# A change to a kernel

A Trainium2 kernel in raw Bass. Each change is traced through the code before it is run; then its result is given, and at the end why.

## The inputs

From the reference program:

~~~python
D_MODEL = 1024
BATCH = 1
SEQ = 1024
DEPTH = 1
DEC_BATCH = 8
DEC_SEQ = 8
PAST_LEN = 2048
PAGE_SIZE = 128
ATTN_HEADS = 8
HEAD_DIM = 64
ATTN_WIDTH = ATTN_HEADS * HEAD_DIM
N_KV_HEADS = 2
KV_GROUP = ATTN_HEADS // N_KV_HEADS
IDX_HEADS = 8
IDX_DIM = 64
INDEX_TOPK = 256
ROPE_THETA = 500000.0
Q_BLOCK = 128
CONV_CH = D_MODEL - ATTN_WIDTH
CONV_WIDTH = 31
D_FF = 4 * D_MODEL
RMS_EPS = 1e-6
LN_EPS = 1e-5
IN_SIZES = (ATTN_WIDTH, N_KV_HEADS * HEAD_DIM, N_KV_HEADS * HEAD_DIM,
            IDX_HEADS * IDX_DIM, IDX_DIM, IDX_HEADS, CONV_CH, CONV_CH)
D_IN = sum(IN_SIZES)
kernel_name = 'hymba_conformer_dsa_decoder_step'
_drawn_inputs = setup_inputs
def setup_inputs(seed: int = 0) -> dict:
    key = jax.random.key(seed)
    ks = jax.random.split(key, 24)
    n_pages = PAST_LEN // PAGE_SIZE
    n_used = DEC_BATCH * n_pages
    n_pool = n_used + n_used // 4
    nrm = jax.random.normal
    f32 = jnp.float32
    page_table = jax.random.permutation(ks[0], n_pool)[:n_used].reshape(DEC_BATCH, n_pages).astype(jnp.int32)
    return {
        'x_prompt': nrm(ks[1], (BATCH, SEQ, D_MODEL), f32),
        'x_sample': nrm(ks[2], (DEC_BATCH, DEC_SEQ, D_MODEL), f32),
        'cache_k': nrm(ks[3], (DEPTH, n_pool, PAGE_SIZE, N_KV_HEADS, HEAD_DIM), f32),
        'cache_v': nrm(ks[4], (DEPTH, n_pool, PAGE_SIZE, N_KV_HEADS, HEAD_DIM), f32),
        'cache_idx_k': nrm(ks[5], (DEPTH, n_pool, PAGE_SIZE, IDX_DIM), f32),
        'state_conv': 0.5 * nrm(ks[6], (DEPTH, DEC_BATCH, CONV_WIDTH - 1, CONV_CH), f32),
        'page_table': page_table,
        'norm_mix_pre': 1.0 + 0.05 * nrm(ks[7], (DEPTH, D_MODEL), f32),
        'w_in': nrm(ks[8], (DEPTH, D_MODEL, D_IN), f32) * D_MODEL ** -0.5,
        'conv_dw_w': nrm(ks[9], (DEPTH, CONV_WIDTH, CONV_CH), f32) * CONV_WIDTH ** -0.5,
        'conv_dw_b': 0.02 * nrm(ks[10], (DEPTH, CONV_CH), f32),
        'conv_ln_g': 1.0 + 0.05 * nrm(ks[11], (DEPTH, CONV_CH), f32),
        'conv_ln_b': 0.02 * nrm(ks[12], (DEPTH, CONV_CH), f32),
        'w_out': nrm(ks[13], (DEPTH, ATTN_WIDTH + CONV_CH, D_MODEL), f32) * (ATTN_WIDTH + CONV_CH) ** -0.5,
        'norm_mix_post': 1.0 + 0.05 * nrm(ks[14], (DEPTH, D_MODEL), f32),
        'norm_mlp_pre': 1.0 + 0.05 * nrm(ks[15], (DEPTH, D_MODEL), f32),
        'w_up': nrm(ks[16], (DEPTH, D_MODEL, D_FF), f32) * D_MODEL ** -0.5,
        'w_down': nrm(ks[17], (DEPTH, D_FF, D_MODEL), f32) * D_FF ** -0.5,
        'norm_mlp_post': 1.0 + 0.05 * nrm(ks[18], (DEPTH, D_MODEL), f32),
    }
def setup_inputs(seed=0):
    import zlib
    import numpy as np
    out = dict(_drawn_inputs(seed))
    spreads = {}
    factors = {'conv_ln_b': 3.777}
    for name, (base, spread) in spreads.items():
        noise = np.random.default_rng([zlib.crc32(name.encode()), seed]).standard_normal(out[name].shape)
        drawn = base * np.exp(spread * noise) if base else spread * noise
        out[name] = __import__('jax').numpy.asarray(drawn.astype(out[name].dtype))
    for name, factor in factors.items():
        out[name] = (out[name] * factor).astype(out[name].dtype)
    return out
~~~

## The kernel

This version passes the check below. Parts that the changes do not touch are left out, as marked.

~~~python
from contextlib import ExitStack
import numpy as np
import concourse.bass as bass
from concourse import mybir
F32 = mybir.dt.float32
BF16 = mybir.dt.bfloat16
U32 = mybir.dt.uint32
I32 = mybir.dt.int32
ALU = mybir.AluOpType
ACT = mybir.ActivationFunctionType
AX_X = mybir.AxisListType.X
P = 128
D = 1024
KC = D // P
SEQ = 1024
NB = 8
NT = 8
T = SEQ + NB * NT
RT = SEQ // P + 1
PAST = 2048
PAGE = 128
NPG = PAST // PAGE
RUN = PAST // P
KEYS = PAST + NT
HD = 64
NH = 8
NKV = 2
GRP = NH // NKV
TOPK = 256
CCH = 512
CC = CCH // P
CW = 31
HIST = CW - 1
# ... lines 34 to 41 left out
GRP_COLS = (512, HD + 2 * P + NH, 512)
GRP_OFF = (0, 512, 512 + GRP_COLS[1])
# ... lines 44 to 46 left out
TCH = ((0, 384), (384, 384), (768, T - 768))
# ... lines 48 to 58 left out
MK_OFF = [P * (i * (i + 1) // 2) for i in range(SEQ // P)]
# ... lines 60 to 67 stand in the diff
        ps = whole.enter_context(nc.psum_tensor("ps", [P, 8, 512], F32))
        bank = [ps[:, i, :] for i in range(8)]
        def sb_in(stack, name, shape, dt=F32):
            return stack.enter_context(nc.sbuf_tensor(name, shape, dt))
        def sem(name):
            return whole.enter_context(nc.semaphore(name))
        m = {}
        m["identf"] = sb_in(whole, "identf", [P, P])
        m["identb"] = sb_in(whole, "identb", [P, P], BF16)
        m["moT"] = sb_in(whole, "moT", [P, KC, T])
# ... lines 78 to 84 stand in the diff
            with ExitStack() as indexer:
                m["qi_even"] = sb_in(indexer, "qi_even", [P, NH // 2, T], F32R)
                m["qi_odd"] = sb_in(indexer, "qi_odd", [P, NH // 2, T], F32R)
                m["kiH"] = sb_in(indexer, "kiH", [P, T], F32R)
# ... lines 89 to 102 stand in the diff
                m["wring"] = sb_in(st, "wring", [P, 2, KC, 512])
# ... lines 104 to 111 left out
def phase_project(nc, st, sem, sb_in, ps, bank, m, a, out):
    identf, hT, wring, gvec, neghalf = m["identf"], m["hT"], m["wring"], m["gvec"], m["neghalf"]
# ... lines 114 to 148 left out
    s_w = [sem(f"p_w{i}") for i in range(2)]
# ... lines 150 to 153 left out
    s_tr = sem("p_tr")
    s_te = sem("p_te")
    s_z = sem("p_z")
    s_ze = sem("p_ze")
# ... lines 158 to 165 left out
    s_zero = sem("p_zero")
# ... lines 167 to 170 left out
    s_s = sem("p_s")
# ... lines 172 to 202 left out
    with nc.Block() as block:
# ... lines 204 to 438 left out
        def _(dve):
# ... lines 440 to 449 left out
            def take_t(u):
# ... lines 451 to 471 left out
                elif g == 1:
                    nc.vector.tensor_copy(kiH[0:HD, cols], src[0:HD, 0, :])
                    nc.vector.tensor_copy(kiH[HD:P, cols], src[0:HD, 0, :])
                    if i == RT - 1:
                        rows = src[0:HD, 0, :].rearrange("p (r b t) -> p r b t", b=2, t=NT)
# ... lines 477 to 501 left out
            for k, (i, h) in enumerate(steps):
# ... lines 503 to 506 left out
                if h == 0:
                    nc.vector.tensor_scalar(o, relus[:, k % 2, 0:n], w, None, ALU.mult).then_inc(s_acc, 1)
                else:
                    dve.wait_ge(s_acc, k)
                    nc.vector.scalar_tensor_tensor(out=o, in0=relus[:, k % 2, 0:n], scalar=w, in1=o,
                                                   op0=ALU.mult, op1=ALU.add).then_inc(s_acc, 1)
# ... lines 513 to 517 left out
            for c, (s, n) in enumerate(key_chunks(KEYS)):
                dve.wait_ge(s_sw, NPAIR * (c + 1))
                if s < PAST:
                    nc.vector.tensor_copy(scoresS[:, s:s + n], bank[c % 2][0:NB * NT, 0:n]).then_inc(s_se, 1)
# ... lines 522 to 556 stand in the diff
    cs = sb_in(st, "csq", [P, 2, RT, HALF])
# ... lines 558 to 578 left out
    s_w = [sem(f"s_w{i}") for i in range(3)]
# ... lines 580 to 587 stand in the diff
    s_cand = sem("s_cand")
# ... lines 589 to 593 left out
    s_tr = sem("s_tr")
    s_te = sem("s_te")
    s_tq = sem("s_tq")
    s_tqe = sem("s_tqe")
    s_z = sem("s_z")
    s_ze = sem("s_ze")
    s_ro = sem("s_ro")
    s_rot = sem("s_rot")
    s_u = sem("s_u")
    s_g = sem("s_g")
    s_um = sem("s_um")
    s_un = sem("s_un")
# ... lines 606 to 612 left out
    def shaped(j, x, s):
        x = x[0:sets[j][0], s]
        return x.rearrange("n (p r) -> n p r", r=RUN) if j == NSET - 1 and s.start == 0 else x
    CONSTS = 6
    BITS = 31
    uunits = [(n, c) for c in range(CC) for n in range(len(TCH))]
    behind = {}
# ... lines 620 to 627 stand in the diff
        def _(sp):
            wr = a["w_rows"].rearrange("(k p) n -> p k n", p=P)
            wu = a["w_u"].rearrange("(k p) n -> p k n", p=P)
            sp.dma_start(wring[:, 0, :, :], wu[:, :, 0:512]).then_inc(s_w[0], 16)
            for name, dst in (("bits", bits), ("allones", allones), ("start", start), ("goal", goal),
                              ("causal", causal), ("cs", cs)):
# ... lines 634 to 652 stand in the diff
            for q, (n, c) in enumerate(uunits):
# ... lines 654 to 669 stand in the diff
                x1, x2 = zz[:, :, 0:HALF], zz[:, :, HALF:ROT]
                cos = cs[0:n, 0, i, :].unsqueeze(1).broadcast_to([n, NH, HALF])
                sin = cs[0:n, 1, i, :].unsqueeze(1).broadcast_to([n, NH, HALF])
                t = [rt[0:n, i % 2, k, :].rearrange("p (h d) -> p h d", d=HALF) for k in range(4)]
                pool.wait_ge(s_ze, i + 1)
                if i >= 2:
                    pool.wait_ge(s_rot, i - 1)
                nc.gpsimd.tensor_tensor(t[0], x1, cos, ALU.mult).then_inc(s_ro, 1)
                nc.gpsimd.tensor_tensor(t[1], x2, sin, ALU.mult).then_inc(s_ro, 1)
                nc.gpsimd.tensor_tensor(t[2], x2, cos, ALU.mult).then_inc(s_ro, 1)
                nc.gpsimd.tensor_tensor(t[3], x1, sin, ALU.mult).then_inc(s_ro, 1)
                pool.wait_ge(s_ro, 5 * i + 4)
# ... lines 682 to 708 stand in the diff
                nc.scalar.activation(m["qT"][:, :, i * P:i * P + n],
                                     bank[i % 2].rearrange("p (c t) -> p c t", c=4)[:, :, 0:n], ACT.Copy,
                                     scale=SCALE).then_inc(s_tqe, 1)
            def take_q(i):
                n = rows_of(i)
                act.wait_ge(s_z, i + 1)
                if i >= 3:
                    act.wait_ge(s_tq, i - 2)
                nc.scalar.copy(z[0:n, i % 3, :], bank[2 + i % 6][0:n, 0:QC]).then_inc(s_ze, 1)
            def take_u(q):
                n, c = uunits[q]
                t0, w = TCH[n]
                wp = min(w, SEQ - t0)
                b0 = 2 + 2 * (q % 3)
                act.wait_ge(s_u, q + 1)
# ... lines 724 to 733 stand in the diff
                    n, sc, mk = sets[j]
# ... lines 735 to 737 left out
                if it == HIST_BIT:
# ... lines 739 to 744 left out
            act.wait_ge(s_tr, HEV + 1)
            nc.scalar.copy(tail[0:HIST, 0, :], bank[0][0:HIST, :]).then_inc(s_te, 1)
            act.wait_ge(s_tr, HEV + 2)
            nc.scalar.copy(tail[0:SROWS, 1, :], bank[1][0:SROWS, :]).then_inc(s_te, 1)
            for it in sorted(behind):
                if it >= BITS:
                    for q in behind[it]:
                        take_u(q)
            taken = [i for it, i in q_behind.items() if it < BITS]
            for i in range(RT + 3):
                if i < RT and i not in taken:
# ... lines 756 to 765 stand in the diff
                pe.wait_ge(s_h, 16)
                for e in range(HEV):
                    r = NB // HEV * HIST
# ... lines 769 to 772 left out
            def turn_q(i):
                n = rows_of(i)
                pe.wait_ge(s_rot, i + 1)
                if i >= 2:
                    pe.wait_ge(s_tqe, i - 1)
                for c in range(GRP):
                    last = nc.tensor.transpose(bank[i % 2][:, c * P:c * P + n], z[0:n, i % 3, c * P:(c + 1) * P],
                                               identf[0:n, 0:n])
                last.then_inc(s_tq, 1)
            for q, (n, c) in enumerate(uunits):
                t0, w = TCH[n]
                pe.wait_ge(s_w[c // 2], 16)
                if q >= 3:
                    pe.wait_ge(s_g, q - 2)
# ... lines 787 to 791 left out
                last.then_inc(s_u, 1)
                if q == 1:
                    turn_history()
            def turn_new_rows():
# ... lines 796 to 802 stand in the diff
                last.then_inc(s_tr, 1)
            pe.wait_ge(s_w[2], 16)
            for i in range(RT):
                n = rows_of(i)
                if i >= 6:
                    pe.wait_ge(s_ze, i - 5)
                else:
                    pe.wait_ge(s_g, len(uunits) - 2 + i // 2)
# ... lines 811 to 813 left out
                last.then_inc(s_z, 1)
                if i == 5:
                    turn_new_rows()
                    pe.wait_ge(s_te, HEV + 2)
                    turn_q(0)
# ... lines 819 to 826 stand in the diff
            for i in range(SEQ // P):
# ... lines 828 to 832 left out
            nc.vector.memset(flip[:].bitcast(F32), 0.0).then_inc(s_init, 1)
# ... lines 834 to 840 stand in the diff
                    n, sc, mk = sets[j]
                    last = nc.vector.tensor_scalar(mk, sc, against[0:n, j:j + 1].bitcast(F32), None, op, ALU.add,
# ... lines 843 to 848 left out
            dve.wait_ge(s_keep, 1)
# ... lines 850 to 865 stand in the diff
                dve.wait_ge(s_keep, 2 * it + 2)
                nc.vector.tensor_tensor(keep[:], keepf[:], bit, ALU.mult).then_inc(s_keep, 1)
                dve.wait_ge(s_keep, 2 * it + 3)
# ... lines 869 to 897 left out
            dve.wait_ge(s_cnt, counted[0])
# ... lines 899 to 904 stand in the diff
                if q >= 2:
                    dve.wait_ge(s_tadd, q - 1)
                for s, _, src in tie_parts(j):
                    last = nc.vector.tensor_scalar(shaped(j, tie[q % 2], s), src, thr[0:n, j:j + 1], None, ALU.is_equal)
# ... lines 909 to 913 left out
                nc.vector.scalar_tensor_tensor(out=tie[q % 2][0:n, 0:w], in0=order[0:n, 0:w], scalar=need[0:n, j:j + 1],
                                               in1=tie[q % 2][0:n, 0:w], op0=ALU.is_le, op1=ALU.mult).then_inc(s_t, 1)
                dve.wait_ge(s_t, 3 * q + 4)
                for s, dst, _ in tie_parts(j):
# ... lines 918 to 924 stand in the diff
    NPAIR = NB // 2
    NBLK = SEQ // P
# ... lines 927 to 932 left out
    vpage0 = sb_in(st, "vpage0", [P, 2, RUN * P])
# ... lines 934 to 936 left out
    probS = sb_in(st, "probS", [P, KEYS])
    late = sb_in(st, "late", [P, 2 * NKV * SEQ])
# ... lines 939 to 943 left out
    with ExitStack() as prompt:
        qS = sb_in(prompt, "qS", [P, 2, NKV, GRP, P], F32R)
# ... lines 946 to 952 stand in the diff
    NST = (NPG + 1) * P
# ... lines 954 to 961 stand in the diff
    s_vn = sem("a_vn")
    s_z = sem("a_z")
    s_bq = sem("a_bq")
    s_kp = [sem(f"a_kp{i}") for i in range(2)]
    s_vp = [sem(f"a_vp{i}") for i in range(2)]
    s_s = sem("a_s")
# ... lines 968 to 987 left out
    s_sn = sem("a_sn")
# ... lines 989 to 996 stand in the diff
    s_var = sem("a_var")
    s_ve = sem("a_ve")
    s_rs = sem("a_rs")
    s_dg = sem("a_dg")
# ... lines 1001 to 1005 left out
    NHD = len(heads)
# ... lines 1007 to 1019 left out
    with nc.Block() as block:
# ... lines 1021 to 1026 left out
        def _(pool):
            def load(cache, dst, b, s):
                pool.indirect_dma_start(out=dst, out_offset=None,
                                        in_=cache.rearrange("a (q r) c -> (a q) (r c)", r=RUN),
                                        in_offset=bass.IndirectOffsetOnAxis(ap=page_row[:, b:b + 1], axis=0)
                                        ).then_inc(s, 16)
            for kv in range(NKV):
                nc.gpsimd.memset(kL[(1 - kv) * HD:(2 - kv) * HD, kv, :].bitcast(F32), 0.0).then_inc(s_kz, 1)
            pool.wait_ge(s_kz, NKV)
# ... lines 1036 to 1043 stand in the diff
                r = rows_of(tiles[-1])
                if r < P:
                    nc.gpsimd.tensor_tensor(lnv[0:r, 1, tiles[-1]:tiles[-1] + 1], lnv[0:r, 0, tiles[-1]:tiles[-1] + 1],
                                            neghalf[0:r, :], ALU.pow)
                    tiles = tiles[:-1]
                cols = slice(tiles[0], tiles[-1] + 1)
                nc.gpsimd.tensor_tensor(lnv[:, 1, cols], lnv[:, 0, cols], neghalf[:].broadcast_to([P, len(tiles)]),
                                        ALU.pow).then_inc(s_rs, 1)
            def load_keys(pr):
# ... lines 1053 to 1071 stand in the diff
                    pool.wait_ge(s_so, k)
                    for b in (2 * k + 2, 2 * k + 3):
                        load(a["cache_v"], vpage[(k + 1) % 2][:, b % 2, :], b, s_vp[(k + 1) % 2])
# ... lines 1075 to 1079 left out
        def _(act):
            def take_turn(e):
                j, b0, nb = turns[e]
# ... lines 1083 to 1092 left out
            def query_high(r):
# ... lines 1094 to 1096 left out
                for kv in range(NKV):
                    rows = slice(kv * HD, (kv + 1) * HD)
# ... lines 1099 to 1130 left out
            def squares(n):
                t0, w = TCH[n]
# ... lines 1133 to 1135 left out
                nc.scalar.activation(sq[:, :, 0:w], conv[:, :, t0:t0 + w], ACT.Square).then_inc(s_sq, 1)
            def swish(n):
                t0, w = TCH[n]
                act.wait_ge(s_nm, n + 1)
                for c in range(CC):
# ... lines 1141 to 1145 left out
                    nc.scalar.activation(gate[:, q % CC, 0:w], y, ACT.Sigmoid, scale=g, bias=b)
                    nc.scalar.activation(y, y, ACT.Identity, scale=g, bias=b).then_inc(s_y, 1)
            def exponentials(k):
                act.wait_ge(s_sm, k + 1)
# ... lines 1150 to 1156 stand in the diff
            act.wait_ge(s_t, len(turns))
# ... lines 1158 to 1173 left out
        def _(pe):
# ... lines 1175 to 1187 left out
            def turn(j):
                pe.wait_ge(s_p, j + 1)
                for e in head_turns[j]:
                    _, b0, nb = turns[e]
# ... lines 1192 to 1270 left out
            def pair_values(pr):
                pe.wait_ge(s_se, SP_TURNS * (pr + 1))
                pe.wait_ge(s_vp[pr % 2], 16 * 2 * (pr // 2 + 1))
# ... lines 1274 to 1282 left out
                last.then_inc(s_so, 1)
# ... lines 1284 to 1291 stand in the diff
                for c in range(CC):
                    last = nc.tensor.matmul(ln_wide[:, 0:w], ones[:], conv[:, c, t0:t0 + w],
# ... lines 1294 to 1304 left out
            def spread_sigma(n):
                pe.wait_ge(s_dg, n + 1)
# ... lines 1307 to 1321 left out
            for k in range(NPAIR):
# ... lines 1323 to 1333 left out
                nc.tensor.transpose(bank[7][:, P:2 * P], aoS[:, k % 2, :], identf[:]).then_inc(s_sa, 1)
                if k + 2 < NPAIR:
                    turn_pages(k + 2, 1)
                if k >= 1:
                    pe.wait_ge(s_sf, 2 * (k + 1))
# ... lines 1339 to 1345 stand in the diff
            def place(r):
# ... lines 1347 to 1349 left out
                nc.vector.tensor_tensor(moT[:, 0:GRP, i * P:(i + 1) * P],
                                        bank[6 + r % 2].rearrange("p (g t) -> p g t", t=P),
                                        rwide[:].rearrange("p (g t) -> p g t", t=P), ALU.mult).then_inc(s_am, 1)
            def query_low(r):
                i = heads[r * NH][0]
                for kv in range(NKV):
                    rows, low = slice(kv * HD, (kv + 1) * HD), slice((1 - kv) * HD, (2 - kv) * HD)
                    dve.wait_ge(s_qh, NKV * r + kv + 1)
                    nc.vector.tensor_tensor(qS[low, r % 2, kv, :, :], qT[rows, :, i * P:(i + 1) * P],
                                            qS[rows, r % 2, kv, :, :], ALU.subtract).then_inc(s_ql, 1)
            dve.wait_ge(s_kz, NKV)
            query_low(0)
            for kv in range(NKV):
                rows = slice(kv * HD, (kv + 1) * HD)
                dve.wait_ge(s_kh, 2 * kv + 1)
                nc.vector.tensor_tensor(kL[rows, kv, :], kT[rows, 0:SEQ], kH[rows, kv, :],
                                        ALU.subtract).then_inc(s_kl, 1)
            for j in range(NHD + 6):
                if j < NHD:
                    i, g, kv = heads[j]
                    n = P * (i + 1)
                    dve.wait_ge(s_s, j + 1)
                    if j >= 4:
                        dve.wait_ge(s_p, j - 3)
                    nc.vector.tensor_reduce(mx[:, j % 4:j % 4 + 1],
                                            ps[:, 2 * (j % 2):2 * (j % 2) + 2, :].rearrange("p b n -> p (b n)")[:, 0:n],
# ... lines 1376 to 1382 stand in the diff
                    place(j // NH - 1)
            dve.wait_ge(s_z, 1)
            for kv in range(NKV):
                rows = slice(kv * HD, (kv + 1) * HD)
                nc.vector.tensor_copy(bq[rows, :, kv, :, :].rearrange("p b g t -> p g b t"),
                                      qT[rows, :, SEQ:T].rearrange("p g (b t) -> p g b t", t=NT)).then_inc(s_bq, 1)
            def normalise(n):
                t0, w = TCH[n]
                dve.wait_ge(s_bc, n + 1)
                nc.vector.tensor_tensor(conv[:, :, t0:t0 + w], conv[:, :, t0:t0 + w],
                                        ln_wide[:, 0:w].unsqueeze(1).broadcast_to([P, CC, w]),
                                        ALU.mult).then_inc(s_nm, 1)
            def centre(n):
                t0, w = TCH[n]
# ... lines 1397 to 1411 left out
            def on_diagonal(n):
# ... lines 1413 to 1419 left out
                last.then_inc(s_dg, 1)
            def swish_product(n):
                t0, w = TCH[n]
                for c in range(CC):
                    q = n * CC + c
                    dve.wait_ge(s_y, q + 1)
                    y = conv[:, c, t0:t0 + w]
                    nc.vector.tensor_tensor(y, y, gate[:, q % CC, 0:w], ALU.mult).then_inc(s_done, 1)
            def maximum(k):
                dve.wait_ge(s_ss, k + 1)
# ... lines 1430 to 1436 stand in the diff
                    dve.wait_ge(s_st, e + 1)
                    if q == 0 and k >= 1:
                        dve.wait_ge(s_so, k)
                    if e == 0:
                        dve.wait_ge(s_o, NHD // NKV)
# ... lines 1442 to 1459 left out
                for kv in range(NKV):
                    rows = slice(kv * HD, (kv + 1) * HD)
                    src = bank[7][rows, P:2 * P].rearrange("p (b k g t) -> p b k g t", b=2, k=NKV, g=GRP)
                    dst = moT[rows, 0:GRP, SEQ + 2 * k * NT:SEQ + 2 * (k + 1) * NT].rearrange(
# ... lines 1464 to 1470 left out
def phase_out_mlp(nc, st, sem, sb_in, ps, bank, m, a, out):
    identf, moT, gvec, neghalf = m["identf"], m["moT"], m["gvec"], m["neghalf"]
# ... lines 1473 to 1475 left out
    NTC = len(TCH)
    xhi = sb_in(st, "xhi", [P, KC, T], F32R)
    xlo = sb_in(st, "xlo", [P, KC, T], F32R)
# ... lines 1479 to 1497 left out
    s_g = sem("o_g")
# ... lines 1499 to 1502 left out
    s_mhi = sem("o_mhi")
# ... lines 1504 to 1534 left out
    UPS, DNS = FG * NTC, KC * NTC
# ... lines 1536 to 1541 stand in the diff
    def groups(eng, body):
# ... lines 1543 to 1553 left out
    with nc.Block() as block:
        @block.sync
        def _(sp):
            def load(n, par, src, w):
                if not (isinstance(n, int) and n < 2):
                    sp.wait_ge(s_wlo, n - 1)
                sp.dma_start(wraw[:, par, :].rearrange("p (k n) -> p k n", n=w), src).then_inc(s_raw[par], 16)
            wo = a["w_out"].rearrange("(k p) n -> p k n", p=P)
            up = a["w_up"].rearrange("(k p) n -> p k n", p=P)
# ... lines 1563 to 1586 left out
        def _(pool):
# ... lines 1588 to 1604 left out
            for s in range(RT + 1):
# ... lines 1606 to 1609 left out
                if s < RT:
# ... lines 1611 to 1613 left out
                    nc.gpsimd.tensor_tensor(x2[0:r, s, :], x2[0:r, s, :], y[0:r, s % 2, :], ALU.add).then_inc(s_x2, 1)
# ... lines 1615 to 1622 left out
        def _(act):
            def high(g, j, slot_of):
                before = j // 2 if g is None else (KC + j) // 2 + g * (UPG // 2)
                act.wait_ge(s_raw[j % 2], (before + 1) * 16)
                if slot_of:
# ... lines 1628 to 1634 stand in the diff
                high(None, n + 1, (None, n - 1) if n >= 1 else None)
                for c, (t0, w) in enumerate(TCH):
# ... lines 1637 to 1640 left out
                    nc.scalar.copy(acc[:, n, t0:t0 + w], bank[b % NBK][:, 0:w]).then_inc(s_oe, 1)
# ... lines 1642 to 1695 left out
        def _(pe):
# ... lines 1697 to 1739 left out
            def body(g, first, last_):
                for j in range(UPG):
# ... lines 1742 to 1747 left out
                    for q, c in outs:
                        t0, w = TCH[c]
# ... lines 1750 to 1775 left out
        @block.vector
# ... lines 1777 to 1783 stand in the diff
                if s < RT:
# ... lines 1785 to 1788 left out
                    nc.vector.scalar_tensor_tensor(out=y[0:r, s % 2, :], in0=both(s)[0:r, :],
                                                   scalar=stat[0:r, 0, 2, s:s + 1], in1=gpost[0:r, :], op0=ALU.mult,
                                                   op1=ALU.mult).then_inc(s_n, 1)
# ... lines 1792 to 1812 left out
            def body(g, first, last):
# ... lines 1814 to 1821 left out
                for b in range(DNS):
                    t0, w = TCH[b % NTC]
                    dve.wait_ge(s_dn, g * DNS + b + 1)
                    src, dst = bank[(UPS + b) % NBK][:, 0:w], acc[:, b // NTC, t0:t0 + w]
# ... lines 1826 to 1885 left out
    q, k, v, qi, ki, wi, ua, ub = np.split(w_in, np.cumsum([512, P, P, 512, HD, NH, CCH])[:7], axis=1)
# ... lines 1887 to 1924 left out
~~~

## The check

Each version is built for the chip and then run in the instruction-level simulator with its race detector on. The run must end, and the outputs must be finite and agree with the reference within bounds. A version can fail by a data race, a semaphore race, a deadlock, NaN or inf, wrong values, a read of memory that it has not written, or a refusal by the build. The simulator fills memory that was never written with NaN and refuses most reads of bytes that still belong to an earlier tile. The race detector takes semaphore waits and drains, with what follows from them, as order. Queue order serves between TensorE's matmuls and transposes, except in the row-tile case below; on another engine it does not order a compute instruction's write after an earlier compute instruction's read, whatever the distance. It also counts as data races, when nothing orders them, two engines on one PSUM bank and 32-partition quadrant, reads included; two matmuls from different row tiles of one tiling mode into one bank and quadrant; and two Pool instructions in which different Q7 cores both read or both write the same 16 partitions, the cores being counted from each operand's start partition. A wait on an engine's compute instruction covers its earlier compute instructions. Most reads of SBUF or PSUM bytes last written under another tensor's name are refused, padding included.

## Change 1, to the kernel above

~~~diff
--- before.py
+++ after.py
@@ -60,8 +60,16 @@
 MK_COLS = P * (SEQ // P) * (SEQ // P + 1) // 2
 ACT_SETS = (2, 5, 6)
 SIDE_PACE = 2.0
-DVE_CC = CC - 1
-CONV_PROMPT = (0, 0, 0, 0, 1, 1, 1, 2)
+PH = 8
+CG = P // PH
+NCG = CC * PH
+XP = (HIST + 2 + SEQ) // PH
+XS = (HIST + 2 + NT) // PH
+XT = XP + NB * XS
+XRUN = XT - XS + 1
+XO = T // PH
+STEPS = 5
+CONV_BANK = 3
 NSET = len(SEL_BLOCKS) + 1
 def build(nc, a, out):
     with ExitStack() as whole:
@@ -78,7 +86,6 @@
         m["gvec"] = sb_in(whole, "gvec", [P, 2 * KC + CC * 3])
         m["page_row"] = sb_in(whole, "page_row", [P, NB], I32)
         m["page_rep"] = sb_in(whole, "page_rep", [P, 2 * NB], I32)
-        m["dw"] = sb_in(whole, "dw", [P, CC, CW])
         m["neghalf"] = sb_in(whole, "neghalf", [P, 1])
         with ExitStack() as qkv:
             F32R = mybir.dt.float32r
@@ -89,14 +96,12 @@
                 m["kiL"] = sb_in(indexer, "kiL", [P, T], F32R)
             m["qT"] = sb_in(qkv, "qT", [P, GRP, T])
             m["mask"] = sb_in(qkv, "mask", [P, MK_COLS], BF16)
-            ubuf = sb_in(qkv, "ubuf", [P, CC * (HIST + SEQ) + CC * NB * (HIST + NT)])
+            m["up"] = sb_in(qkv, "up", [P, NCG, XT])
             m["kT"] = sb_in(qkv, "kT", [P, T])
             m["v"] = sb_in(qkv, "v", [P, RT, P])
             m["maskS"] = sb_in(qkv, "maskS", [NB * NT, KEYS], BF16)
             m["rep"] = sb_in(qkv, "rep", [NB * NT, NB // 2, P])
             m["repb"] = sb_in(qkv, "repb", [NB * NT, NB // 2, P], BF16)
-            m["u"] = ubuf[:, 0:CC * (HIST + SEQ)].rearrange("p (c t) -> p c t", c=CC)
-            m["us"] = ubuf[:, CC * (HIST + SEQ):].rearrange("p (c b t) -> p c b t", c=CC, b=NB)
             with ExitStack() as st:
                 m["hT"] = sb_in(st, "hT", [P, KC, T])
                 m["scoresS"] = sb_in(st, "scoresS", [NB * NT, KEYS])
@@ -522,35 +527,26 @@
                 else:
                     nc.vector.tensor_tensor(scoresS[:, s:s + n], bank[c % 2][0:NB * NT, 0:n], limS[:],
                                             ALU.min).then_inc(s_se, 1)
-def convolution(nc, m, s_cv):
-    conv, u, dw, gvec = m["moT"][:, CC:KC, :], m["u"], m["dw"], m["gvec"]
-    taps = [0]
-    def convolve(dve, n):
-        for k in range(taps[0], min(taps[0] + n, DVE_CC * CW)):
-            c, j = divmod(k, CW)
-            o, src = conv[:, c, 0:SEQ], u[:, c, j:j + SEQ]
-            if j == 0:
-                nc.vector.tensor_scalar(o, src, dw[:, c, 0:1], gvec[:, 2 * KC + c:2 * KC + c + 1],
-                                        ALU.mult, ALU.add).then_inc(s_cv, 1)
-            else:
-                dve.wait_ge(s_cv, k)
-                nc.vector.scalar_tensor_tensor(out=o, in0=src, scalar=dw[:, c, j:j + 1], in1=o,
-                                               op0=ALU.mult, op1=ALU.add).then_inc(s_cv, 1)
-            taps[0] = k + 1
-    return convolve
 def phase_select(nc, st, sem, sb_in, ps, bank, m, a, out):
     identf, hT, wring, gvec = m["identf"], m["hT"], m["wring"], m["gvec"]
     moT, mask, maskS, scoresS = m["moT"], m["mask"], m["maskS"], m["scoresS"]
-    u, us = m["u"], m["us"]
+    up = m["up"]
     scores = moT[:, 0:CC, :].rearrange("p c t -> p (c t)")
     conv = moT[:, CC:KC, :]
-    wq = sb_in(st, "wq", [P, KC, GRP_COLS[2]])
+    upr = conv.rearrange("p c t -> p (c t)")[:, 0:CC * PH * XP].rearrange("p (c s x) -> p c s x", c=CC, s=PH)
+    usm = sb_in(st, "usm", [P, CC, PH, NB * XS])
+    wq = wring[:, 0, :, :]
     SROWS = NB * NT
     QC = GRP_COLS[2]
-    gate = sb_in(st, "gate", [P, 2, 384])
+    stage = sb_in(st, "stage", [P, 3 * STEPS * P])
+    gate = stage[:, 0:768].rearrange("p (b t) -> p b t", b=2)
+    ua = stage[:, 768:1536].rearrange("p (b t) -> p b t", b=2)
+    wdiag = stage[:].rearrange("p (b n) -> p b n", b=3)
+    dwp = sb_in(st, "dwp", [P, NCG, STEPS * PH])
+    eye = sb_in(st, "eye", [P, CG])
+    ulast = sb_in(st, "ulast", [P, CC, HIST])
     unew = sb_in(st, "unew", [P, CC, SROWS])
     hist = sb_in(st, "hist", [NB * HIST // 2, 2, CCH])
-    tapS = sb_in(st, "tapS", [P, CC, NB, NT])
     tail = hist
     z = sb_in(st, "zq", [P, 3, QC])
     rt = sb_in(st, "rtq", [P, 2, 4, NH * HALF])
@@ -580,8 +576,13 @@
     s_h = sem("s_h")
     s_ho = sem("s_ho")
     s_dw = sem("s_dw")
-    s_cv = m["s_cv"] = sem("s_cv")
-    s_cs = sem("s_cs")
+    s_zero = sem("s_zero")
+    s_eye = sem("s_eye")
+    s_in = [sem(f"s_in{i}") for i in range(2)]
+    s_dg = sem("s_dg")
+    s_cg = sem("s_cg")
+    s_ce = sem("s_ce")
+    s_co = [sem(f"s_co{i}") for i in range(2)]
     s_init = sem("s_init")
     s_cnt = sem("s_cnt")
     s_acnt = sem("s_acnt")
@@ -620,8 +621,9 @@
     for q in range(len(uunits)):
         behind.setdefault(int((q + 1) * SIDE_PACE) + 1, []).append(q)
     q_behind = {int(len(uunits) * SIDE_PACE + 1.4 * (i + 1)) + 1: i for i in range(3)}
-    FIRST_TAP = int(len(TCH) * SIDE_PACE) + 3
     HIST_BIT = 4
+    NCB = -(-NCG // CONV_BANK)
+    conv_groups = lambda k: range(CONV_BANK * k, min(CONV_BANK * (k + 1), NCG))
     HEV = 2
     with nc.Block() as block:
         @block.sync
@@ -634,19 +636,45 @@
                 sp.dma_start(dst[:], a[name]).then_inc(s_c, 16)
             sp.dma_start(wring[:, 1, :, :], wu[:, :, 512:1024]).then_inc(s_w[1], 16)
             sp.dma_start(hist[:], a["state_conv"].rearrange("(s r) c -> r s c", s=2)).then_inc(s_h, 16)
-            sp.dma_start(m["dw"][:], a["dw"]).then_inc(s_dw, 16)
-            sp.dma_start(wq[:], wr[:, :, GRP_OFF[2]:]).then_inc(s_w[2], 16)
+            sp.wait_ge(s_u, len(uunits) // 2)
+            sp.dma_start(wq, wr[:, :, GRP_OFF[2]:]).then_inc(s_w[2], 16)
+            sp.wait_ge(s_zero, 3)
+            for s in range(PH):
+                y0 = PH + 1 - s
+                for q in range(PH):
+                    sp.dma_start(dwp[s * CG:(s + 1) * CG, q * CC:(q + 1) * CC, y0:y0 + CW],
+                                 a["dw"][q * CG:(q + 1) * CG, :, :]).then_inc(s_dw, 16)
             st_rows = a["state_conv"].rearrange("(b r) c -> b r c", b=NB)
             sp.dma_start(out["conv_s"][:, 0:HIST - NT, :], st_rows[:, NT:HIST, :]).then_inc(s_ho, 16)
+            sp.wait_ge(s_um, len(uunits))
+            sp.wait_ge(s_un, 1)
+            sp.wait_ge(s_te, HEV)
+            for q in range(PH):
+                for s in range(PH):
+                    rows, groups = slice(s * CG, (s + 1) * CG), slice(q * CC, (q + 1) * CC)
+                    sp.dma_start(up[rows, groups, 0:XP], upr[q * CG:(q + 1) * CG, :, s, :]).then_inc(s_in[q // 4], 16)
+                    sp.dma_start(up[rows, groups, XP:XT], usm[q * CG:(q + 1) * CG, :, s, :]).then_inc(s_in[q // 4], 16)
             sp.wait_ge(s_te, HEV + 1)
             sp.dma_start(out["conv_p"], tail[0:HIST, 0, :]).then_inc(s_ho, 16)
             sp.wait_ge(s_te, HEV + 2)
             for b in range(NB):
                 sp.dma_start(out["conv_s"][b, HIST - NT:HIST, :], tail[b * NT:(b + 1) * NT, 1, :]).then_inc(s_ho, 16)
+            for i in range(2):
+                sp.wait_ge(s_in[i], 16 * 8 * PH)
+            for q in range(PH):
+                sp.wait_ge(s_ce, -(-CC * (q + 1) // CONV_BANK))
+                for r in range(PH):
+                    o = PH - 1 - r
+                    sp.dma_start(conv[q * CG:(q + 1) * CG, :, o * XO:(o + 1) * XO],
+                                 up[r * CG:(r + 1) * CG, q * CC:(q + 1) * CC, 0:XO]).then_inc(s_co[q // 4], 16)
             sp.wait_ge(s_ho, 16 * (2 + NB))
+            for i in range(2):
+                sp.wait_ge(s_co[i], 16 * 4 * PH)
         @block.gpsimd
         def _(pool):
-            nc.gpsimd.memset(u[:, :, 0:HIST], 0.0)
+            nc.gpsimd.memset(usm[:], 0.0).then_inc(s_zero, 1)
+            nc.gpsimd.memset(upr[:, :, :, 0:(HIST + 2) // PH], 0.0).then_inc(s_zero, 1)
+            nc.gpsimd.memset(dwp[:], 0.0).then_inc(s_zero, 1)
             nc.gpsimd.tensor_copy(m["repb"][:], m["rep"][:])
             nc.gpsimd.tensor_copy(m["identb"][:], identf[:])
             pool.wait_ge(s_c, 16 * CONSTS)
@@ -654,16 +682,32 @@
                 t0, w = TCH[n]
                 pool.wait_ge(s_g, q + 1)
                 wp = min(w, SEQ - t0)
-                o = u[:, c, HIST + t0:HIST + t0 + wp]
-                last = nc.gpsimd.tensor_tensor(o, o, gate[:, q % 2, 0:wp], ALU.mult)
+                x0 = (HIST + 2 + t0) // PH
+                o = upr[:, c, :, x0:x0 + wp // PH].rearrange("p s x -> p x s")
+                last = nc.gpsimd.tensor_tensor(o, ua[:, q % 2, 0:wp].rearrange("p (x s) -> p x s", s=PH),
+                                               gate[:, q % 2, 0:wp].rearrange("p (x s) -> p x s", s=PH), ALU.mult)
                 if wp < w:
-                    o = unew[:, c, :]
-                    last = nc.gpsimd.tensor_tensor(o, o, gate[:, q % 2, wp:w], ALU.mult)
+                    nc.gpsimd.tensor_tensor(ulast[:, c, :], ua[:, q % 2, wp - HIST:wp], gate[:, q % 2, wp - HIST:wp],
+                                            ALU.mult)
+                    last = nc.gpsimd.tensor_tensor(unew[:, c, :], ua[:, q % 2, wp:w], gate[:, q % 2, wp:w], ALU.mult)
                 last.then_inc(s_um, 1)
             pool.wait_ge(s_um, len(uunits))
             for c in range(CC):
-                last = nc.gpsimd.tensor_copy(us[:, c, :, HIST:HIST + NT], unew[:, c, :].rearrange("p (b t) -> p b t", t=NT))
+                last = nc.gpsimd.tensor_copy(
+                    usm[:, c, :, :].rearrange("p s (b x) -> p b s x", x=XS)[:, :, :, XS - 1],
+                    unew[:, c, :].rearrange("p (b t) -> p b t", t=NT))
             last.then_inc(s_un, 1)
+            def diagonal(g):
+                if g >= 3:
+                    pool.wait_ge(s_cg, g - 2)
+                nc.gpsimd.tensor_tensor(wdiag[:, g % 3, :].rearrange("p (y c) -> p y c", c=CG),
+                                        eye[:].unsqueeze(1).broadcast_to([P, STEPS * PH, CG]),
+                                        dwp[:, g, :].unsqueeze(2).broadcast_to([P, STEPS * PH, CG]),
+                                        ALU.mult).then_inc(s_dg, 1)
+            pool.wait_ge(s_eye, 1)
+            pool.wait_ge(s_dw, 16 * PH * PH)
+            for g in range(3):
+                diagonal(g)
             for i in range(RT):
                 n = rows_of(i)
                 zz = z[0:n, i % 3, :].rearrange("p (h d) -> p h d", d=HD)
@@ -682,27 +726,20 @@
                 nc.gpsimd.tensor_tensor(x1, t[0], t[1], ALU.subtract).then_inc(s_ro, 1)
                 pool.wait_ge(s_ro, 5 * i + 5)
                 nc.gpsimd.tensor_tensor(x2, t[2], t[3], ALU.add).then_inc(s_rot, 1)
-            pool.wait_ge(s_dw, 16)
-            pool.wait_ge(s_te, HEV)
-            pool.wait_ge(s_un, 1)
-            o = conv[:, :, SEQ:T].rearrange("p c (b t) -> p c b t", t=NT)
-            spread4 = lambda x: x.unsqueeze(2).unsqueeze(3).broadcast_to([P, CC, NB, NT])
-            for j in range(CW):
-                if j >= 1:
-                    pool.wait_ge(s_cs, 2 * j)
-                nc.gpsimd.tensor_tensor(tapS[:], us[:, :, :, j:j + NT], spread4(m["dw"][:, :, j]),
-                                        ALU.mult).then_inc(s_cs, 1)
-                pool.wait_ge(s_cs, 2 * j + 1)
-                nc.gpsimd.tensor_tensor(o, tapS[:], spread4(gvec[:, 2 * KC:2 * KC + CC]) if j == 0 else o,
-                                        ALU.add).then_inc(s_cs, 1)
+            for g in range(3, NCG):
+                diagonal(g)
         @block.scalar
         def _(act):
             def take_history(e):
                 act.wait_ge(s_tr, e + 1)
                 hb = NB // HEV
-                nc.scalar.copy(us[:, :, e * hb:(e + 1) * hb, 0:HIST],
-                               bank[e].rearrange("p (c r) -> p c r", c=CC)[:, :, 0:hb * HIST].rearrange(
-                                   "p c (b r) -> p c b r", b=hb)).then_inc(s_te, 1)
+                src = bank[e].rearrange("p (c r) -> p c r", c=CC)[:, :, 0:hb * HIST].rearrange("p c (b r) -> p c b r", b=hb)
+                dst = usm[:, :, :, e * hb * XS:(e + 1) * hb * XS].rearrange("p c s (b x) -> p c b x s", x=XS)
+                nc.scalar.copy(dst[:, :, :, 0, 2:PH], src[:, :, :, 0:PH - 2])
+                for c in range(CC):
+                    last = nc.scalar.copy(dst[:, c, :, 1:XS - 1, :],
+                                          src[:, c, :, PH - 2:HIST].rearrange("p b (x s) -> p b x s", s=PH))
+                last.then_inc(s_te, 1)
             def take_turn(i):
                 n = rows_of(i)
                 act.wait_ge(s_tq, i + 1)
@@ -724,10 +761,14 @@
                 if q >= 2:
                     act.wait_ge(s_um, q - 1)
                 nc.scalar.activation(gate[:, q % 2, 0:w], bank[b0 + 1][:, 0:w], ACT.Sigmoid)
-                last = nc.scalar.copy(u[:, c, HIST + t0:HIST + t0 + wp], bank[b0][:, 0:wp])
-                if wp < w:
-                    last = nc.scalar.copy(unew[:, c, :], bank[b0][:, wp:w])
-                last.then_inc(s_g, 1)
+                nc.scalar.copy(ua[:, q % 2, 0:w], bank[b0][:, 0:w]).then_inc(s_g, 1)
+            def take_conv(k):
+                g0, ng = conv_groups(k).start, len(conv_groups(k))
+                act.wait_ge(s_cg, g0 + ng)
+                src = bank[2 + (RT + k) % 6][:, 0:CONV_BANK * XRUN].rearrange("p (g x) -> p g x", x=XRUN)[:, 0:ng, :]
+                nc.scalar.copy(up[:, g0:g0 + ng, 0:SEQ // PH], src[:, :, 0:SEQ // PH])
+                late = src[:, :, SEQ // PH:].rearrange("p g (b x) -> p g b x", x=XS)[:, :, :, XS - 1]
+                nc.scalar.copy(up[:, g0:g0 + ng, SEQ // PH:XO], late).then_inc(s_ce, 1)
             for it in range(BITS):
                 act.wait_ge(s_cand, it + 1)
                 for j in ACT_SETS:
@@ -756,10 +797,14 @@
                     take_q(i)
                 if i >= 3:
                     take_turn(i - 3)
+            for k in range(NCB - 3):
+                take_conv(k)
             for q, j in enumerate(TIE_ORDER):
                 act.wait_ge(s_tadd, q + 1)
                 mk = sets[j][2]
                 nc.scalar.activation(mk, mk, ACT.Copy, scale=BIG, bias=-BIG)
+            for k in range(NCB - 3, NCB):
+                take_conv(k)
         @block.tensor
         def _(pe):
             def turn_history():
@@ -796,7 +841,7 @@
                 pe.wait_ge(s_um, len(uunits))
                 pe.wait_ge(s_te, HEV)
                 for c in range(CC):
-                    last = nc.tensor.transpose(bank[0][0:HIST, c * P:(c + 1) * P], u[:, c, SEQ:SEQ + HIST], identf[:])
+                    last = nc.tensor.transpose(bank[0][0:HIST, c * P:(c + 1) * P], ulast[:, c, :], identf[:])
                 last.then_inc(s_tr, 1)
                 for c in range(CC):
                     last = nc.tensor.transpose(bank[1][0:SROWS, c * P:(c + 1) * P], unew[:, c, :], identf[:])
@@ -819,8 +864,23 @@
                     turn_q(1)
                 if i >= 5:
                     turn_q(i - 3)
-            for i in range(RT - 3, RT):
-                turn_q(i)
+            def conv_bank(k):
+                if k < 6:
+                    pe.wait_ge(s_ze, RT + k - 5)
+                else:
+                    pe.wait_ge(s_ce, k - 5)
+                for g in conv_groups(k):
+                    pe.wait_ge(s_in[g // CC // 4], 16 * 8 * PH)
+                    pe.wait_ge(s_dg, g + 1)
+                    o = bank[2 + (RT + k) % 6][:, (g % CONV_BANK) * XRUN:(g % CONV_BANK + 1) * XRUN]
+                    for j in range(STEPS):
+                        last = nc.tensor.matmul(o, wdiag[:, g % 3, j * P:(j + 1) * P], up[:, g, j:j + XRUN],
+                                                start=(j == 0), stop=(j == STEPS - 1))
+                    last.then_inc(s_cg, 1)
+            for k in range(NCB):
+                conv_bank(k)
+                if k < 3:
+                    turn_q(RT - 3 + k)
         @block.vector
         def _(dve):
             dve.wait_ge(s_c, 16 * CONSTS)
@@ -834,7 +894,7 @@
             nc.vector.memset(count[:], 0.0).then_inc(s_init, 1)
             nc.vector.tensor_copy(v[:], start[:, 0, :]).then_inc(s_init, 1)
             dve.wait_ge(s_init, 4)
-            convolve = m["convolve"] = convolution(nc, m, s_cv)
+            nc.vector.tensor_reduce(eye[:], identf[:].rearrange("p (s c) -> p c s", c=CG), AX_X, ALU.add).then_inc(s_eye, 1)
             counted = [0]
             def count_all(which, against, op):
                 for j in which:
@@ -850,16 +910,11 @@
             nc.vector.copy_predicated(v[:], keep[:], start[:, 1, :])
             nc.vector.copy_predicated(flip[:], keep[:], allones[:]).then_inc(s_v, 1)
             for it in range(BITS):
-                if it == FIRST_TAP:
-                    dve.wait_ge(s_dw, 16)
-                    dve.wait_ge(s_um, len(TCH))
                 dve.wait_ge(s_v, it + 1)
                 bit = bits[:, it:it + 1].broadcast_to([P, NSET])
                 nc.vector.tensor_tensor(cand[:], v[:], bit, ALU.bitwise_xor).then_inc(s_cand, 1)
                 dve.wait_ge(s_cand, it + 1)
                 count_all(dve_sets, cand, ALU.is_ge)
-                if it >= FIRST_TAP:
-                    convolve(dve, 1)
                 dve.wait_ge(s_cnt, it + 2)
                 dve.wait_ge(s_acnt, it + 1)
                 nc.vector.tensor_tensor(keepf[:], count[:], goal[:], ALU.is_ge).then_inc(s_keep, 1)
@@ -899,6 +954,7 @@
             nc.vector.tensor_scalar(need[:], count[:], -1.0, float(TOPK), ALU.mult, ALU.add).then_inc(s_t, 1)
             dve.wait_ge(s_t, 1)
             dve.wait_ge(s_u, len(uunits))
+            dve.wait_ge(s_z, RT)
             for q, j in enumerate(TIE_ORDER):
                 n, sc, mk = sets[j]
                 w = sc.shape[1]
@@ -918,7 +974,7 @@
                     last = nc.vector.tensor_tensor(dst, dst, shaped(j, tie[q % 2], s), ALU.add)
                 last.then_inc(s_tadd, 1)
 def phase_attend(nc, st, sem, sb_in, ps, bank, m, a, out):
-    gvec, neghalf, u, dw, s_cv = m["gvec"], m["neghalf"], m["u"], m["dw"], m["s_cv"]
+    gvec, neghalf = m["gvec"], m["neghalf"]
     conv = m["moT"][:, CC:KC, :]
     identf, identb, moT, mask, maskS = m["identf"], m["identb"], m["moT"], m["mask"], m["maskS"]
     qT, kT, v, repb = m["qT"], m["kT"], m["v"], m["repb"]
@@ -946,7 +1002,8 @@
         kH = sb_in(prompt, "kH", [P, NKV, SEQ], F32R)
         kL = sb_in(prompt, "kL", [P, NKV, SEQ], F32R)
     with ExitStack() as sample:
-        vpage1 = sb_in(sample, "vpage1", [P, 2, RUN * P])
+        sq = sb_in(sample, "sq", [P, CC, 384])
+    vpage1 = m["up"][:].rearrange("p g x -> p (g x)")[:, 0:2 * RUN * P].rearrange("p (b n) -> p b n", b=2)
     vpage = [vpage0, vpage1]
     prob = kpT[:].rearrange("p s n -> p (s n)")[:, 0:3 * SEQ].rearrange("p (s n) -> p s n", s=3)
     probT = late[:].rearrange("p (s k b t) -> p s k b t", s=2, k=NKV, b=NBLK)
@@ -954,8 +1011,6 @@
     probST = late[:, 0:NST].rearrange("p (j t) -> p j t", t=P)
     gate = late[:, NST:NST + CC * 384].rearrange("p (c t) -> p c t", c=CC)
     spread = late[:, NST + CC * 384:NST + CC * 384 + 3 * P].rearrange("p (q t) -> p q t", t=P)
-    product = probS[:, 0:SEQ]
-    sq = u[:, :, 0:384]
     ln_wide = bank[7][:, 0:384]
     ln_var = bank[7][:, 384:384 + RT]
     s_c = sem("a_c")
@@ -989,8 +1044,7 @@
     s_sa = sem("a_sa")
     s_sx = sem("a_sx")
     s_sf = sem("a_sf")
-    s_cp = sem("a_cp")
-    s_ca = sem("a_ca")
+    s_cb = sem("a_cb")
     s_sum = sem("a_sum")
     s_cen = sem("a_cen")
     s_sq = sem("a_sq")
@@ -1036,8 +1090,8 @@
             nc.gpsimd.memset(bq[:], 0.0).then_inc(s_z, 1)
             for b in range(2):
                 load(a["cache_k"], kpage[:, b, :], b, s_kp[b])
-            for b in range(2):
-                load(a["cache_v"], vpage0[:, b, :], b, s_vp[0])
+            for b in range(4):
+                load(a["cache_v"], vpage[b // 2][:, b % 2, :], b, s_vp[b // 2])
             def inverse_sigma(n):
                 pool.wait_ge(s_ve, n + 1)
                 tiles = ln_tiles[n]
@@ -1053,19 +1107,6 @@
                 for b in (2 * pr, 2 * pr + 1):
                     pool.wait_ge(s_kt, NPG // 4 * (b - 1))
                     load(a["cache_k"], kpage[:, b % 2, :], b, s_kp[b % 2])
-            c = CC - 1
-            o = conv[:, c, 0:SEQ]
-            nc.gpsimd.tensor_scalar(o, u[:, c, 0:SEQ], dw[:, c, 0:1], gvec[:, 2 * KC + c:2 * KC + c + 1],
-                                    ALU.mult, ALU.add).then_inc(s_ca, 1)
-            for j in range(1, CW):
-                pool.wait_ge(s_ca, j)
-                nc.gpsimd.tensor_scalar(product, u[:, c, j:j + SEQ], dw[:, c, j:j + 1], 0.0,
-                                        ALU.mult, ALU.add).then_inc(s_cp, 1)
-                pool.wait_ge(s_cp, j)
-                nc.gpsimd.tensor_tensor(o, o, product, ALU.add).then_inc(s_ca, 1)
-            pool.wait_ge(s_s, NHD)
-            for b in (2, 3):
-                load(a["cache_v"], vpage1[:, b % 2, :], b, s_vp[1])
             load_keys(1)
             for k in range(NPAIR):
                 if 1 <= k < NPAIR - 1:
@@ -1150,7 +1191,6 @@
                 if k >= 1:
                     act.wait_ge(s_st, SP_TURNS * k)
                 else:
-                    act.wait_ge(s_ca, CW)
                     act.wait_ge(s_e, len(turns))
                 nc.scalar.activation(probS[:], ps[:, 0:5, :].rearrange("p b n -> p (b n)")[:, 0:KEYS], ACT.Exp,
                                      bias=sm[:, 0, k:k + 1], accum_out=sm[:, 1, k:k + 1]).then_inc(s_sp, 1)
@@ -1284,8 +1324,7 @@
             def channel_sums(n):
                 t0, w = TCH[n]
                 pe.wait_ge(s_c, 16)
-                pe.wait_ge(s_cv, DVE_CC * CW)
-                pe.wait_ge(s_ca, CW)
+                pe.wait_ge(s_cb, CC)
                 pe.wait_ge(s_sf, 2 * (n + 1))
                 if n >= 1:
                     pe.wait_ge(s_nm, n)
@@ -1339,7 +1378,6 @@
                     spread_sigma(k - 1)
         @block.vector
         def _(dve):
-            convolve = m["convolve"]
             def invert(r):
                 dve.wait_ge(s_p, NH * (r + 1))
                 nc.vector.reciprocal(rinv[:, r % 2, :], rsum[:, r % 2, :]).then_inc(s_ri, 1)
@@ -1376,7 +1414,10 @@
                                             AX_X, ALU.max, negate=True).then_inc(s_m, 1)
                     if j % NH == 3 and j // NH + 1 < NBLK:
                         query_low(j // NH + 1)
-                    convolve(dve, CONV_PROMPT[i])
+                    if NH <= j < NH + CC:
+                        c = j - NH
+                        nc.vector.tensor_scalar(conv[:, c, :], conv[:, c, :], gvec[:, 2 * KC + c:2 * KC + c + 1], None,
+                                                ALU.add).then_inc(s_cb, 1)
                 if j >= 8 and j % NH == 0:
                     invert(j // NH - 1)
                 if j >= 12 and j % NH == 4:
@@ -1430,7 +1471,6 @@
                 nc.vector.tensor_reduce(sm[:, 0, k:k + 1], ps[:, 0:5, :].rearrange("p b n -> p (b n)")[:, 0:KEYS],
                                         AX_X, ALU.max, negate=True).then_inc(s_sm, 1)
             maximum(0)
-            convolve(dve, DVE_CC * CW)
             for k in range(NPAIR):
                 for q in range(SP_TURNS):
                     e = SP_TURNS * k + q
@@ -1536,6 +1576,10 @@
     UPG = 2 * FG
     NBK = 6
     assert OB % NBK == 0 and (UPS + DNS) % NBK == 0 and KC * FG * P * P // P == FG * D
+    def in_time(x, t0, w):
+        return x[:, CC:KC, t0:t0 + w].rearrange("p c (x o) -> p c x o", o=PH)
+    def by_phase(t0, w):
+        return moT[:, CC:KC, :].rearrange("p c (o x) -> p c x o", o=PH)[:, :, t0 // PH:(t0 + w) // PH, :]
     def both(i):
         b = 2 * (i % 3)
         return ps[:, b:b + 2, :].rearrange("p b n -> p (b n)")
@@ -1628,7 +1672,8 @@
                     unit_used(act, *slot_of)
                 nc.scalar.copy(whi[:, j % 2, :], wraw[:, j % 2, :]).then_inc(s_whi, 1)
             for c, (t0, w) in enumerate(TCH):
-                nc.scalar.copy(xhi[:, :, t0:t0 + w], moT[:, :, t0:t0 + w]).then_inc(s_mhi, 1)
+                nc.scalar.copy(xhi[:, 0:CC, t0:t0 + w], moT[:, 0:CC, t0:t0 + w])
+                nc.scalar.copy(in_time(xhi, t0, w), by_phase(t0, w)).then_inc(s_mhi, 1)
                 if c == 0:
                     high(None, 0, None)
             for n in range(KC):
@@ -1777,7 +1822,9 @@
         def _(dve):
             for c, (t0, w) in enumerate(TCH):
                 dve.wait_ge(s_mhi, c + 1)
-                nc.vector.tensor_tensor(xlo[:, :, t0:t0 + w], moT[:, :, t0:t0 + w], xhi[:, :, t0:t0 + w],
+                nc.vector.tensor_tensor(xlo[:, 0:CC, t0:t0 + w], moT[:, 0:CC, t0:t0 + w], xhi[:, 0:CC, t0:t0 + w],
+                                        ALU.subtract)
+                nc.vector.tensor_tensor(in_time(xlo, t0, w), by_phase(t0, w), in_time(xhi, t0, w),
                                         ALU.subtract).then_inc(s_mlo, 1)
             dve.wait_ge(s_g, 16)
             for s in range(RT + 2):
~~~

### Trace

1. Hunks in order.
- Constants: PH=8, CG=16, NCG=32, XP=132, XS=5, XT=172, XRUN=168, XO=136, STEPS=5, CONV_BANK=3.
- build: `dw` and `ubuf` go, `up` [P,32,172] comes.
- Select setup: `upr` is a view of the conv half of moT; `usm`, `stage` (gate, ua, wdiag), `dwp`, `eye` and `ulast` are new; `wq` becomes wring slot 0. New semaphores are s_zero, s_eye, s_in, s_dg, s_cg, s_ce, s_co.
- SP: weight, regroup and return DMAs.
- Pool: three memsets, gated products, `diagonal`.
- Act: `take_history` into `usm`, `take_u` into `ua`, `take_conv`.
- PE: tail from `ulast`, `conv_bank`.
- DVE: `eye`, taps removed, a wait on s_z.
- Attend: bias add with s_cb, `vpage1` on `up`, `sq` its own tensor, Pool taps gone.
- Out: `by_phase` and `in_time`.

2. Is the tap arithmetic right? u at time t sits at padded index t+32 = 8x+s. Output 8x+r needs tap j at padded index 8x+r+2+j, so in step J the tap is j = 8J+s-r-2. `dwp` puts tap j at y = 9-s+j, and step J, column slot o reads y = 8J+o, giving j = 8J+o-9+s. With o = 7-r the two agree. The largest y0+CW is 9+31 = 40 = STEPS*PH. `eye` sums the identity over s and leaves 1 where p%16 == c. The values hold.

3. Do the ranges fit? `upr` needs 4*8*132 = 4224 of 4352 elements. Product x0 is 4, 52, 100, and the last chunk, with wp 256, ends at 132. The moving operand ends at 4+168 = 172. Three groups take 504 of 512 PSUM columns, one group finished before the next starts, so a cleared has_written bit harms no open sum. Sample outputs are at 132+5b, and `late` picks 128+5b+4, the same columns. In range.

4. DMA counts. s_dw: 64 DMAs give 1024 = 16*PH*PH. Each s_in: 4*8*2 = 64 DMAs give 1024 = 16*8*PH. Each s_co: 32 DMAs give 512. Every wait takes the full total, so partial completions cannot fake it. The return into conv overwrites `upr` only after both s_in totals. It waits s_ce at ceil(4(q+1)/3): 2 for q=0, 6 for q=3, 11 for q=7, which covers groups 0 to 4q+3.

5. Slot returns with phase 7-r at partition block r, and `o = PH - 1 - r` stores it at column o*136. `by_phase` reads (o x) and `in_time` writes (x o), so time 8x+o is restored. The layer norm works column by column and does not mind the order.

6. PSUM reuse. conv_bank(0) uses bank 2+9%6 = 5, last used by z tile 3, and waits s_ze >= 4. k=5 uses bank 4, z tile 8, and waits s_ze >= 9. k=6 uses bank 5 again and waits s_ce >= 1. Closed by those waits.

7. Can it deadlock? conv_bank(0) needs diagonals 0 to 2, issued before the rotations. turn_q(6) follows it. Diagonal 3 comes after rotation 8, which needs take_q(8), which waits s_tq >= 6, and turn_q(5) has run by then. take_turn(7) needs turn_q(7) after conv_bank(1), whose diagonals 3 to 5 need s_cg 1 to 3 from bank 0. No cycle.

8. `stage` is shared by gate, ua and wdiag. Pool waits s_um == 12 before the diagonals, and each s_um follows the s_g of the Act writes. wring slot 0 is reloaded after s_u >= 6; units 0 to 5 are c = 0 and 1, exactly the slot 0 users. Both are ordered.

9. First writers of `usm`. Pool: `nc.gpsimd.memset(usm[:], 0.0).then_inc(s_zero, 1)` covers every byte. Act: `nc.scalar.copy(dst[:, :, :, 0, 2:PH], ...)` and the four copies after it write the history slots, which lie inside that memset. Before the change the Pool memset touched only `u[:, :, 0:HIST]`, and the history went to `us`, disjoint bytes. So a new write-after-write pair on two engines exists. What orders it?

10. `take_history` waits only `s_tr >= e + 1`. That comes from `turn_history`, run by PE after unit 1. PE has waited s_w[0] and s_h there; the s_g wait starts at q >= 3. The DMAs behind s_w[0] and s_h are issued by SP before its first wait on s_zero, so nothing of Pool's is behind them.

11. Does another wait of Act cover it? History is taken at HIST_BIT = 4. Act has waited s_cand up to 5, which comes from DVE, whose printed waits up to there are on s_c, s_init, s_v, s_cand, s_cnt, s_acnt and s_keep. Units fall at int((q+1)*2)+1: unit 0 at bit 3, unit 1 at 5, unit 2 at 7. take_u waits s_um only for q >= 2, so Act's first printed tie to Pool comes at bit 7, after the history.

12. Could an unprinted line close it? The only s_zero waiter added is `sp.wait_ge(s_zero, 3)`, in SP. Old Pool code signalled nothing before its first s_um, so unchanged lines could carry the order only by a wait on s_um, for which the old disjoint buffers gave no cause. Lines 739 to 744 and 769 to 772 are left out; the printed chain has no edge.

13. Later, SP waits s_un and s_te before reading `usm`; each covers its own writer and neither orders the memset before the Act copies. The Trainium skill's overview says engines run in parallel and synchronise only through semaphores, so likely timing (memset early, bit 4 late) is not order.

14. Weighing: the arithmetic, counts, banks and waits elsewhere hold. The unordered pair is the Pool memset of `usm` against Act's history copies. In practice the memset probably lands first and the values would be right, but the detector goes by order. The forecast is a data race on `usm`, with some doubt left by the omitted lines.

Verdict before the run: it fails with a data race (chance of passing: 17 in 100).

### Result

The version failed with a data race.

~~~text
RaceCondition: Single-core race (core 0)
WRITE(usm) without proper synchronization with prior op WRITE(usm) which is Pool instruction #136, but this WRITE is only synchronized with Pool instructions through #135.
Prior Instruction I-2066 :  PL Memset out=[dt.float32@usm_set:[[1280, 128], [1, 1280]]] mode=Const constant=0  update:S[s_zero]++1
Current Instruction I-2286 : ACT TensorCopy wait:S[s_tr]>=1 out=[dt.float32@usm_set+80:[[1280, 128], [320, 4], [5, 4], [40, 6]]] in=[dt.float32@ps_set:[[4096, 128], [128, 4], [30, 4], [1, 6]]] 
~~~

## Trying a fix

Step 9 found this: I-2066 is Pool's usm memset, instruction #136, while I-2286 is the first history copy in Act, waiting only for s_tr>=1 and synchronized with Pool through #135. Act needs a wait on the memset's own s_zero increment inside take_history.

~~~diff
--- before.py
+++ after.py
@@ -732,4 +732,5 @@
         def _(act):
             def take_history(e):
+                act.wait_ge(s_zero, 1)
                 act.wait_ge(s_tr, e + 1)
                 hb = NB // HEV
~~~

The first s_zero increment belongs to the usm memset, so the wait orders all history copies after it. The two later increments come from the same engine after the counted one, so a count of 1 is safe. No deadlock follows: Pool issues the three memsets before its first printed wait in this block. The other two memsets are covered by SP's wait for 3. What remains is a second fault hidden in the regrouping, the return or a left-out line. Chance of passing: 80 in 100.

The patched version passed the check.

The run confirms that the reported pair is ordered and that no further fault showed in the simulator; the patched version was not run on a chip. `act.wait_ge(s_zero, 1)` cures the fault. It counts the first of Pool's three memsets, so Act need not wait for the other two, and no part of the change is given up.

## Why change 1 failed

The rule is the checker's: only semaphore waits, with what follows from them, order two engines. The Trainium skill's overview says the same of the chip, so the hazard is real there: a late memset would zero history. The memset stands early and would probably land first; that was not run. Before the change the memset covered `u[:, :, 0:HIST]` and the history went to `us`, disjoint bytes that needed no wait.

The trace in hindsight. The forecast was right. Step 9 found the pair, and steps 10 and 11 decided it: `s_tr` carries nothing from Pool in the printed lines, and the unit bits 3, 5 and 7 put Act's first printed `s_um` wait after bit 4. Step 12 rested partly on left-out lines; the message settles that doubt. The patched version keeps the layout, counts and `conv_bank` order of steps 2 to 8, and its pass shows that they work in the simulator.

To carry over. When a change widens a memset on one engine, or moves another engine's writes into the memset's buffer, look for a wait that takes the second writer past the memset, and do not count a wait placed only before the later readers.
